# A change to a kernel

A Trainium2 kernel in raw Bass. Each change is traced through the code before it is run; then its result is given, and at the end why.

## The inputs

From the reference program:

~~~python
D_MODEL = 1024
BATCH = 1
SEQ = 256
DEPTH = 2
N_MIXERS = 2
HEAD_DIM = 64
N_HEADS = D_MODEL // HEAD_DIM
ATTN_WIDTH = N_HEADS * HEAD_DIM
ROPE_THETA = 10000.0
NORM_EPS = 1e-6
NSA_KV_HEADS = 2
NSA_GROUP = N_HEADS // NSA_KV_HEADS
NSA_KV_WIDTH = NSA_KV_HEADS * HEAD_DIM
NSA_BRANCHES = 3
CMP_LEN = 32
CMP_STRIDE = 16
CMP_HIDDEN = 256
SLC_LEN = 64
SLC_TOP = 16
WIN_LEN = 512
NSA_IN = ATTN_WIDTH + 6 * NSA_KV_WIDTH + ATTN_WIDTH + NSA_BRANCHES * N_HEADS
SLC_Q_BLOCK = 32
WIN_Q_BLOCK = 128
DIL_PATTERNS = ((128, 1), (512, 4), (2048, 16))
DIL_GROUP_HEADS = (N_HEADS - 2 * (N_HEADS // 3), N_HEADS // 3, N_HEADS // 3)
DIL_IN = 4 * ATTN_WIDTH
DIL_Q_BLOCK = 32
CHUNK = 64
Q_BLOCK = 128
NEG_INF = -1e30
LN_EPS = 1e-5
RMS_EPS = 1e-6
MLA_HEADS = 8
MLA_Q_RANK = 384
MLA_KV_RANK = 256
MLA_NOPE = 64
MLA_ROPE = 32
MLA_V = 64
SWA_HEADS = 8
SWA_KV_HEADS = 2
SWA_WINDOW = 128
SWA_LEFT_CHUNKS = SWA_WINDOW // CHUNK
FOX_HEADS = 8
CK_HEADS = 8
CK_LEFT_CHUNKS = 8
def setup_inputs(seed=0):
    out = dict(first_inputs(seed))
    for name, value in second_inputs(seed + 1).items():
        if name != "x":
            out[name + "_2"] = value
    return out
def setup_inputs(seed=0):
    import zlib
    import numpy as np
    out = dict(_drawn_inputs(seed))
    spreads = {}
    factors = {'norm_g': 4.83,
     'ada_b': 4.11,
     'nsa_pe_k': 8.0,
     'nsa_pe_v': 8.0,
     'nsa_ck_w1': 3.87,
     'nsa_ck_w2': 3.81,
     'ab_q_norm_2': 8.0,
     'ab_kv_norm_2': 8.0,
     'ab_sinks_2': 8.0,
     'cd_rel_bias_2': 7.991}
    for name, (base, spread) in spreads.items():
        noise = np.random.default_rng([zlib.crc32(name.encode()), seed]).standard_normal(out[name].shape)
        drawn = base * np.exp(spread * noise) if base else spread * noise
        out[name] = jnp.asarray(drawn.astype(out[name].dtype))
    for name, factor in factors.items():
        out[name] = (out[name] * factor).astype(out[name].dtype)
    return out
~~~

## The kernel

This version passes the check below. Parts that the changes do not touch are left out, as marked.

~~~python
from contextlib import ExitStack
import numpy as np
import concourse.bass as bass
from concourse import mybir
P = 128
D = 1024
T = 256
NT = T // P
KT = D // P
H = 16
DH = 64
HALF = DH // 2
SLOTS = 2
SLOT = 3072
ADA_W = 512
ADA_K = KT // 2
EARLY = (2, 0, 3, 1)
LATE_BLOCKS = ((0, 4), (0, 5), (1, 2), (1, 3), (1, 0), (1, 1), (1, 4), (1, 5))
LATE_NSA = 6
NSA_C, NSA_W = 8, 358
# ... lines 21 to 23 left out
OUT_C, OUT_W, OUT_K = 4, 512, KT // 2
LATE = len(LATE_BLOCKS)
# ... lines 26 to 58 left out
    def done(self, ins, sem=None):
# ... lines 60 to 69 left out
class Signals:
    def __init__(self, ctx, nc, stage, names):
        self.s = {n: ctx.enter_context(nc.semaphore(f"{stage}_{n}")) for n in names.split()}
# ... lines 73 to 79 left out
def two_stacks(nc, a, out):
    with ExitStack() as ctx:
        def sem(name):
            return ctx.enter_context(nc.semaphore(name))
        def stage(name, names):
            return Signals(ctx, nc, name, names)
        at_byte = [-(-nc.sbuf_base // 32) * 32]
        place = {}
        def sb(name, shape, dt=F32, over=None, skip=0):
            size = -(-4 * int(np.prod(shape[1:])) // 32) * 32
            if over is None:
                place[name] = at_byte[0]
                at_byte[0] += size
                assert at_byte[0] <= nc.sbuf_top, (name, at_byte[0], nc.sbuf_top)
            else:
                place[name] = place[over] + skip
            return nc.alloc_sbuf_tensor_at(name, list(shape), dt, offset=place[name])
# ... lines 97 to 99 left out
        hTh = sb("hTh", [P, KT, T], F32R)
# ... lines 101 to 106 left out
        wlo = [sb("wlo0", [P, SLOT], F32R), sb("wlo1", [P, SLOT], F32R, over="qT", skip=4 * SLOT)]
# ... lines 108 to 110 left out
        hidr = sb("hidr", [P, 2, 256], over="probT", skip=2048)
        sil = sb("sil", [P, 2, T], over="u")
        act = sb("act", [P, 2, T], over="u", skip=4 * 2 * T)
        acth = sb("acth", [P, 2, T], F32R, over="u", skip=8 * 2 * T)
        actl = sb("actl", [P, 2, T], F32R, over="u", skip=12 * 2 * T)
        hT2 = sb("hT2", [P, KT, 2, T], F32R, over="u", skip=16 * 2 * T)
        gsum = sb("gsum", [P, 2, T], over="u", skip=16 * 2 * T + 8 * KT * T)
        oTl = sb("oTl", [P, OUT_K, T], F32R, over="q2T", skip=4 * OUT_K * T)
        out_lo1 = sb("out_lo1", [P, OUT_K * OUT_W], F32R, over="rotk")
        out_hi3 = sb("out_hi3", [P, OUT_K * OUT_W], F32R, over="u")
        out_lo3 = sb("out_lo3", [P, OUT_K * OUT_W], F32R, over="u", skip=24576)
# ... lines 122 to 124 left out
        cTl = sb("cTl", [P, 5, T], F32R, over="mod0", skip=4 * 5 * T)
# ... lines 126 to 140 left out
        ones = sb("ones", [P, P])
# ... lines 142 to 153 left out
        G = [ctx.enter_context(nc.psum_tensor(f"G{i}", [P, 512], F32)) for i in range(4)]
        S = [ctx.enter_context(nc.psum_tensor(f"S{i}", [P, 512], F32)) for i in range(2)]
        TB = [ctx.enter_context(nc.psum_tensor(f"T{i}", [P, 512], F32)) for i in range(2)]
        SB = [S, G[0:2]]
# ... lines 158 to 174 left out
        q_gain, kv_gain = small[:, 0:384], small[:, 384:640]
        sinks, forget = small[:, 640:648], small[:, 648:656]
        csil = small[:, 656:656 + KT]
# ... lines 178 to 183 stand in the diff
        sc_flat = kT[:, 4:6, :].rearrange("p a t -> p (a t)")[:, 0:NT * H * NCMP]
        sc = sc_flat.rearrange("p (h n) -> p h n", n=NCMP)
# ... lines 186 to 188 left out
        landed = [sem(f"slot{i}_landed") for i in range(SLOTS)]
# ... lines 190 to 197 left out
        bias8_free = sem("bias8_free")
        dve_step, act_step, pool_step = sem("dve_step"), sem("act_step"), sem("pool_step")
# ... lines 200 to 206 stand in the diff
        out_ready, shared_ready, item_done = sem("out_ready"), sem("shared_ready"), sem("item_done")
        proj = {n: stage(n, "full taken") for n in ("nsa_in", "dil_in", "ab_in", "uq", "ukv", "cd_in")}
        outp = stage("outp", "full taken")
        ffn = [stage(f"ffn{i}", "gu_hi gu_lo dn_hi dn_lo gu_full gate_sum up_sum silu_done hidden high act_ready tiles alpha_set") for i in range(2)]
        att = stage("att", "scores maxes probs turns turned pv outs")
        nsa_s = stage("nsa", "pos_turned pos_taken cmp_copied cmp_sub cmp_summed kc_ready blocks hidden hidden_act hid_turned hid_taken hid8 kv_full kcT_ready vbd scored cmp_exp cmp_prob cmp_turned cmp_taken cmp_out cmp_added added rot_ready keys_ready gates_exp v_ready")
        dil_s = stage("dil", "rot_ready lse_in lse_out v_ready share gated")
        ab_s = stage("ab", "c_ready nope rot_ready v_ready squared sink_in sink_exp")
        cd_s = stage("cd", "f_in f_exp f_ln f_ready cum aug_ready v_ready")
# ... lines 216 to 224 left out
        for name, count in (("nsa_in", NSA_C), ("w1", 2), ("late", LATE_NSA + 2), ("nsa_out", OUT_C),
                            ("dil_in", 2 * DIL_C), ("late_gate", 2 * (LATE - LATE_NSA)), ("dil_out", OUT_C), ("ab_in", AB_C), ("uq", 1), ("ukv", 1),
# ... lines 227 to 229 left out
            if name not in ("w1", "late", "late_gate"):
# ... lines 231 to 235 left out
        late_item = [first["late"] + i for i in range(LATE_NSA + 2)] + [first["late_gate"] + i for i in range(2 * (LATE - LATE_NSA))]
        def shared_late(c):
            return 2 <= c < LATE_NSA
        def late_part(c, half):
            return 2 * c + half + 1 if c < 2 else c + 3 if c < LATE_NSA else LATE_NSA + 2 * (c - LATE_NSA) + half + 3
        near_raw = [sb("near0", [P, ADA_K, ADA_W], over="wlo0"), sb("near1", [P, ADA_K, ADA_W], over="hTh")]
        near = sb("near", [P, ADA_K, ADA_W], over="whi0")
        w1_early = [u[:, :, 1792:2816].rearrange("p t (k w) -> p t k w", k=4), tok[:].rearrange("p t (k w) -> p t k w", k=4)]
        w1_early_landed = [sem("w1_0_landed"), sem("w1_1_landed")]
        early_raw = [sb(f"early{i}", [P, ADA_K, ADA_W], over=o, skip=s)
                     for i, (o, s) in enumerate([("u", 8192 * q) for q in range(4)] * 2)]
        def out_high(item):
            half = OUT_K * OUT_W // 2
# ... lines 249 to 252 left out
        def out_low(item):
            half = OUT_K * OUT_W // 2
            part = (wlo[0], out_lo1, wlo[1], out_lo3)[item]
            return [part[:, 0:half], part[:, half:2 * half]]
        def out_tile(parts, k):
            return parts[k // 2][:, (k % 2) * OUT_W:(k % 2 + 1) * OUT_W]
        OUT_BANK = ((0, 1), (3, 2))
# ... lines 260 to 269 left out
        def wait_landed(eng, n, more=0):
            eng.wait_ge(landed[n % SLOTS], more * 16 + 16 * (n // SLOTS + 1))
# ... lines 272 to 279 left out
        NSA_OUT_LOW = LATE_NSA - 2 + OUT_QUARTERS - 1
        def split_done(name, item):
            return NSA_OUT_LOW + 2 * APART.index(name) + item + 1 + (1 if name == "cd_out" else 0)
# ... lines 283 to 288 left out
        def released(n):
            if n in late_item:
                return late["part"], late_item.index(n) + 1
# ... lines 292 to 303 left out
            if name in HALVED:
                return lo_done, part0[name] + 2 * m + 2
# ... lines 306 to 312 stand in the diff
            for half in range(half0, 2):
                n = late_item[late_part(c, half) - 1]
                wait_landed(pe, n)
                w = tiles_of(n, ADA_K, ADA_W)
# ... lines 317 to 333 stand in the diff
        SHARED = ("nsa_rot", "dil_rot", "ab_rot", "cd_rot")
        drawn0, drawn_n = {}, 0
        def plan_turn(name, groups, split=False):
            turns[name] = (groups, *turn_n, split)
            turn_n[0] += len(groups)
            turn_n[1] += sum(len(takes) for g, (_, takes) in enumerate(groups) if name not in SHARED or g % 2 == 0)
# ... lines 340 to 350 left out
        def turned_all(name):
            groups, _, t0, l0, split = turns[name]
            return (turn["low"], l0 + len(groups)) if split else (turn["taken"], t0 + sum(len(takes) for _, takes in groups))
# ... lines 354 to 356 left out
        def of_tile(groups, t):
            return [(g, group) for g, group in enumerate(groups) if t is None or g // TILE_GROUPS == t]
# ... lines 359 to 364 left out
        def turn_src(name, g, take):
            rows, cols, dst, n = take
            return turn_bank(name, g)[rows[0]:rows[1], cols[0]:cols[1]].rearrange("p (n c) -> p n c", n=n)[:, :, P - dst.shape[2]:]
        def turn_pe(pe, name, ready=None, tile=None, only=None):
            groups, _, t0, l0, split = turns[name]
            for g, (srcs, takes) in of_tile(groups, tile) if only is None else ((only, groups[only]),):
# ... lines 371 to 375 left out
                elif name not in SHARED and g >= 2 and turn_bank(name, g) is turn_bank(name, g - 2):
                    pe.wait_ge(*((turn["low"], l0 + g - 1) if split else (turn["taken"], t0 + (g - 1) * len(takes))))
                for n, (src, width) in enumerate(srcs):
                    ins = pe.transpose(turn_bank(name, g)[0:width, n * P:(n + 1) * P], src, ident)
                ins.then_inc(turn["turned"], 1)
        def turn_act(act_, name, tile=None, only=None):
            groups, g0 = turns[name][0:2]
            for g, (srcs, takes) in of_tile(groups, tile) if only is None else ((only, groups[only]),):
                if name in SHARED and g % 2 == 1:
                    continue
                act_.wait_ge(turn["turned"], g0 + g + 1)
                for take in takes:
                    act_.copy(take[2], turn_src(name, g, take)).then_inc(turn["taken"], 1)
# ... lines 389 to 394 left out
        def weave_turn(pe, name, k):
            if k >= 2:
                pe.wait_ge(woven["taken"], woven0[name] + k - 1)
            for b, (src, width) in enumerate(woven_groups[name][k][0]):
                ins = pe.transpose(G[3 - k % 2][0:width, b * P:(b + 1) * P], src, ident)
            ins.then_inc(woven["turned"], 1)
        def weave_draw(dve, name, k):
            dve.wait_ge(woven["turned"], woven0[name] + k + 1)
            rows, cols, dst, n = woven_groups[name][k][1][0]
            dve.tensor_copy(dst, G[3 - k % 2][rows[0]:rows[1], cols[0]:cols[1]].rearrange("p (n c) -> p n c", n=n)).then_inc(woven["taken"], 1)
        def turn_low(dve, name, tile=None, only=None):
            groups, _, t0, _, _ = turns[name]
            for g, (srcs, takes) in of_tile(groups, tile) if only is None else ((only, groups[only]),):
                dve.wait_ge(turn["taken"], t0 + g + 1)
                rows, cols, dst, n = takes[0]
# ... lines 410 to 434 left out
        turn_full = rows_to(hTh, blocks_of(tok))
        turn_resid = rows_to(hTh, blocks_of(x))
# ... lines 437 to 443 left out
        def att_pe(pe, name, behind=None, after=None, bank_free=None):
# ... lines 445 to 460 left out
            for p in range(pairs + 2):
                if p < pairs:
# ... lines 463 to 467 left out
                    for q, k, bank in two:
                        pe.matmul(bank[:, P:SW], q[:, P:T], k[:, 0:T], start=True, stop=True).then_inc(att["scores"], 1)
# ... lines 470 to 487 left out
        def att_dve(dve, tl, name, bias_of, scale_of, take, sink=None, between=None, behind=None):
# ... lines 489 to 491 left out
            for p in range(n // 2 + 2):
                for i in (2 * p, 2 * p + 1):
                    if i < n:
# ... lines 495 to 497 left out
                        s, bank, bias, h = scr[:, i % 4, :], SB[p % 2][i % 2], bias_of(i), i % H
# ... lines 499 to 509 left out
                if sink is not None and 2 * p < n and sink(2 * p) is not None:
                    rows = slice(2 * p, 2 * p + 2)
                    dve.wait_ge(att["maxes"], 2 * (b0 + 2 * p + 2))
                    done(TT(den[:, rows, :], negmax[:, rows, :], over(sinks[:, 2 * p - 8:2 * p - 6], 2, NT), ALU.add), ab_s["sink_in"])
                if p >= 2:
                    dve.wait_ge(att["pv"], b0 + 2 * p - 2)
                    o, jobs_of = att_outs(name, p - 2), slice(2 * p - 4, 2 * p - 2)
                    rows = slice((2 * p - 4) % H, (2 * p - 4) % H + 2)
                    summed = o[:, :, :, DH:DH + 1]
                    if sink is not None and sink(2 * p - 4) is not None:
                        dve.wait_ge(ab_s["sink_exp"], p - 5)
                        summed = den[:, rows, :].unsqueeze(3)
# ... lines 522 to 525 left out
        def att_act(act_, name, sink=lambda i: False, between=None, behind=None):
            n, b0 = len(att_jobs[name]), att_base[name]
            def copies(p):
                for j in (2 * p - 2, 2 * p - 1):
                    act_.wait_ge(att["turns"], b0 + j + 1)
                    if j >= 4:
                        act_.wait_ge(att["pv"], b0 + j - 3)
                    act_.copy(probT[:, j % 4, :], TB[j % 2][:, 0:SW]).then_inc(att["turned"], 1)
            for p in range(n // 2 + 1):
                if p == n // 2 - 1:
                    copies(p)
                for i in (2 * p, 2 * p + 1):
                    if i < n:
                        act_.wait_ge(att["maxes"], 2 * (b0 + i) + 2)
                        h, s = i % H, scr[:, i % 4, :]
                        act_.activation(s[:, 1:1 + P], s[:, 1:1 + P], ACT.Exp, bias=negmax[:, h, 0:1], scale=-1.0).then_inc(att["probs"], 1)
# ... lines 542 to 545 left out
                if p >= 1:
                    if p != n // 2 - 1:
                        copies(p)
                    if sink(2 * p - 2):
                        rows = slice(2 * p - 2, 2 * p)
                        act_.wait_ge(ab_s["sink_in"], p - 4)
                        act_.activation(den[:, rows, :], den[:, rows, :], ACT.Exp).then_inc(ab_s["sink_exp"], 1)
# ... lines 553 to 610 left out
        def _(sp):
            def fetch(n, src, cols):
                if n >= SLOTS:
                    sp.wait_ge(*released(n - SLOTS))
                sp.dma_start(slot_of(n, cols), src).then_inc(landed[n % SLOTS], 16)
            def group(name, srcs, cols):
# ... lines 617 to 619 left out
                if count > 2 * SLOTS:
                    with sp.Fori(1, count // SLOTS) as i:
                        for j in range(SLOTS):
# ... lines 623 to 625 left out
                            sp.dma_start(slot_of(n0 + j, cols), srcs[i * SLOTS + j]).then_inc(landed[(n0 + j) % SLOTS], 16)
# ... lines 627 to 630 left out
            for b, block_of in enumerate(EARLY):
                if b >= 2:
                    sp.wait_ge(early["part"], b - 1)
# ... lines 634 to 641 left out
            for half in range(2):
                at = slice(half * NSA_HALF, (half + 1) * NSA_HALF)
                sp.dma_start(third_raw[:, at], a["nsa_w_in"][2][:, at]).then_inc(landed[0], 16)
            def fetch_w1(i):
                sp.dma_start(w1_early[i], a["cmp_w1"][i].rearrange("p (t k w) -> p t k w", t=2, k=4)).then_inc(w1_early_landed[i], 16)
            for n in range(2, NSA_C):
                if n > 2:
                    fetch(n, a["nsa_w_in"][n], KT * NSA_W)
                if n == 2:
                    sp.wait_ge(early["full"], len(EARLY))
# ... lines 652 to 700 left out
        def _(pool):
            pool.memset(cb[:], 0.0).then_inc(consts_set, 1)
            pool.memset(mhalf[:], -0.5).then_inc(consts_set, 1)
            pool.memset(ones[:], 1.0).then_inc(consts_set, 1)
# ... lines 705 to 769 left out
            def high_quarter(quarter):
                n, w = first["nsa_out"], OUT_K * OUT_W // 4
                if quarter == 0:
                    pool.wait_ge(landed[n % 2], 16 * (n // 2 + 1))
# ... lines 774 to 785 left out
            def split_item(name):
                pool.wait_ge(used, split0[name] - 1)
                for item in range(2):
                    n = first[name] + item
                    pool.wait_ge(landed[n % 2], 16 * (n // 2 + 1))
# ... lines 791 to 854 left out
        def _(pe):
# ... lines 856 to 859 left out
            def gemm_chunk(name, st, m, j, w, n_k=KT, between=None):
                pe.wait_ge(lo_done, m * (2 if name in HALVED else 1) + (part0[name] + 1))
                wh, wl = (part[j % 2][:, 0:n_k * w].rearrange("p (k w) -> p k w", k=n_k) for part in (whi, wlo))
                for t in range(NT):
# ... lines 864 to 870 left out
                    ins.then_inc(st["full"] if t == 0 else used, 1)
# ... lines 872 to 875 left out
            def gemm(name, st, count, w, before, turn_name, ready, banks_free=None, between=None, behind=None):
# ... lines 877 to 894 left out
                chunk_part(0, 0, range(KT)).then_inc(st["full"], 1)
# ... lines 896 to 901 left out
                chunk_part(1, 0, range(turn_after, KT)).then_inc(st["full"], 1)
# ... lines 903 to 918 left out
            def wide(name, st, k0, k_n, w, free):
# ... lines 920 to 922 left out
                for t in range(NT):
                    for half in range(2):
# ... lines 925 to 929 left out
                        ins.then_inc(st["full"] if (t, half) != (1, 1) else used, 1)
# ... lines 931 to 989 left out
            def project_out(i, name, half_ready, all_ready, next_turn, next_ready, early=True):
                l0 = turns[f"o{i}"][3]
                def item(n, t, low_):
                    half, late_half = n // 2, n % 2
                    bank = G[OUT_BANK[half][t]]
# ... lines 995 to 1018 left out
                item(1, 0, 3).then_inc(outp["full"], 1)
                item(2, 0, 3)
                item(3, 0, 3).then_inc(outp["full"], 1)
                item(1, 1, 4).then_inc(outp["full"], 1)
# ... lines 1023 to 1025 left out
                item(3, 1, 4).then_inc(outp["full"], 1)
# ... lines 1027 to 1030 left out
            def first_products(c, t, half, k0=0, k1=KT // 2):
# ... lines 1032 to 1034 left out
                for k in range(half * KT // 2 + k0, half * KT // 2 + k1):
                    ins = split_products(G[2 * c + t][:, 0:NSA_W], hTh[:, k, t * P:(t + 1) * P], hTl[:, k, t * P:(t + 1) * P],
# ... lines 1037 to 1041 left out
            for b in range(len(EARLY)):
                bank = S[b % 2]
                for half in range(2):
                    pe.wait_ge(early_landed[2 * (b % 2) + half], 16 * (b // 2 + 1))
                    for k in range(ADA_K):
                        ins = pe.matmul(bank[32 * k:32 * k + 32, :], cb[:, half * ADA_K + k, :], early_raw[2 * b + half][:, k, :],
                                        start=(half == 0), stop=(half == 1))
                ins.then_inc(early["part"], 1)
                if b == 2:
                    first_products(0, 0, 0)
                elif b == 3:
# ... lines 1053 to 1055 left out
                pe.wait_ge(early["summed"], b + 1)
                at = EARLY[b] * ADA_W
                pe.matmul(early_bank[b][:], ones[:], mod0[:, at:at + ADA_W], start=True, stop=True).then_inc(early["full"], 1)
# ... lines 1059 to 1067 left out
                if b % 2 == 1:
                    for t in range(NT):
                        pe.wait_ge(early["taken"], 2 * (b // 2) + t + 1)
# ... lines 1071 to 1075 left out
            for m in range(NSA_C):
                if m >= 2:
                    pe.wait_ge(st["taken"], 2 * (m - 1))
                if m < 2:
                    first_products(m, 0, 1).then_inc(st["full"], 1)
# ... lines 1081 to 1156 left out
            def nsa_behind(p):
                if p == 0:
                    wait_turned(pe, "nsa_rot")
                    compressed_kv()
# ... lines 1161 to 1170 stand in the diff
                    if p == 2:
                        pe.wait_ge(nsa_s["cmp_sub"], 1)
# ... lines 1173 to 1191 stand in the diff
                wh, wl = (part[j][:, 0:DIL_K * DIL_W].rearrange("p (k w) -> p k w", k=DIL_K) for part in (whi, wlo))
                for k in range(DIL_K):
                    if t == 0 and k % 2 == 0:
                        pe.wait_ge(lo_done, m * 2 + (part0["dil_in"] + 1 + k // 2))
                    kk, ts = j * DIL_K + k, slice(t * P, (t + 1) * P)
                    ins = split_products(G[2 * block + t][:], hTh[:, kk, ts], hTl[:, kk, ts], wh[:, k, :], wl[:, k, :],
# ... lines 1198 to 1204 left out
            dil_item(1, 1, 0, 0).then_inc(st["full"], 1)
# ... lines 1206 to 1210 left out
            def dil_block(b, block):
                pe.wait_ge(st["taken"], b * 2 - 2)
                for j in range(2):
                    for t in range(NT):
# ... lines 1215 to 1217 left out
                        elif j == 1:
                            ins.then_inc(st["full"], 1)
# ... lines 1220 to 1227 left out
                turn_pe(pe, "dil_rot", rotated, only=g)
            pe.wait_ge(proj["dil_in"]["taken"], 2 * DIL_C)
# ... lines 1230 to 1240 stand in the diff
                if p == 2:
# ... lines 1242 to 1255 stand in the diff
            project_out(1, "dil_out", (out_ready, 3), (out_ready, 4), "x0", norm_tiles(2), early=False)
            def latents_turn():
# ... lines 1258 to 1299 left out
            def decay_behind(m):
                if m == CD_C - 1:
# ... lines 1302 to 1304 left out
                    pe.matmul(S[0][:, 8:16], ones[:], f[:, 0:8], start=False, stop=True).then_inc(cd_s["cum"], 1)
# ... lines 1306 to 1322 left out
        def _(sc_e):
# ... lines 1324 to 1329 left out
            def high(name, q, j, cols, halves=(0, 1)):
                n0, k0 = first[name], split0[name]
                n = n0 + j
                sc_e.wait_ge(landed[n % 2], q * 16 + 16 * (n // 2 + 1))
                early = name in ("dil_in", "ab_in") and isinstance(q, int) and (q, j) == (0, 0)
                if not early and (not isinstance(q, int) or k0 + 2 * q + j >= 2):
                    sc_e.wait_ge(used, q * 2 + (k0 + j - 1))
                raw = third_raw if name == "nsa_in" and (q, j) == (1, 0) else ring[:, n % 2, 0:cols]
                if name in HALVED:
                    for half in halves:
                        if early:
                            sc_e.wait_ge(used, k0 - (1 if (name, half) == ("ab_in", 1) else 2))
                        at = slice(half * cols // 2, (half + 1) * cols // 2)
                        sc_e.copy(whi[(k0 + j) % 2][:, at], raw[:, at]).then_inc(hi_done, 1)
                else:
                    sc_e.copy(whi[(k0 + j) % 2][:, 0:cols], raw).then_inc(hi_done, 1)
            def high_out(name, item, halves=(0, 1)):
                n = first[name] + item
                sc_e.wait_ge(landed[n % 2], 16 * (n // 2 + 1))
                raw, parts = ring[:, n % 2, 0:OUT_K * OUT_W], out_high(item)
                if item in (1, 3):
                    for half in halves:
                        at = half * OUT_K * OUT_W // 2
                        ins = sc_e.copy(parts[half], raw[:, at:at + OUT_K * OUT_W // 2])
                        if item == 3 or half == 1:
                            ins.then_inc(hi_done, 1)
                else:
                    sc_e.copy(whi[1][:, 0:OUT_K * OUT_W], raw).then_inc(hi_done, 1)
            def take_chunk(name, st, q, j, w, silu=False):
                at = q * (2 * w) + j * w
                for t in range(NT):
                    if t == 0:
                        sc_e.wait_ge(st["full"], q * 2 + j + 1)
# ... lines 1363 to 1367 left out
                    else:
                        sc_e.copy(dst, bank_of(name, j, t)[:, 0:w]).then_inc(st["taken"], 1)
            def project_in(name, turn_name, count, w, before_last=None, silu_from=None, behind=None):
# ... lines 1371 to 1378 left out
                else:
# ... lines 1380 to 1382 left out
                    row_squares(("dil_in", "ab_in").index(name), 1)
# ... lines 1384 to 1413 left out
            def early_high(j, half):
                n, at = first["cd_in"] + j, slice(half * KT * CD_W // 2, (half + 1) * KT * CD_W // 2)
                sc_e.wait_ge(landed[n % 2], 16 * (n // 2 + 1))
# ... lines 1417 to 1420 left out
                sc_e.copy(whi[j][:, at], ring[:, n % 2, at]).then_inc(hi_done, 1)
# ... lines 1422 to 1438 left out
            def take_wide(name, st, at, w, behind=None):
                for t in range(NT):
                    for half in range(2):
                        n = 2 * t + half
                        if n < 3:
                            sc_e.wait_ge(st["full"], n + 1)
                        else:
                            sc_e.wait_ge(used, split0[name] + 1)
                        sc_e.copy(u[:, t, at + half * w:at + (half + 1) * w], G[n][:, 0:w]).then_inc(st["taken"], 1)
                    if behind is not None:
                        behind(t)
            def ffn_act(name, turn_name, st):
                n0, k0 = first[name], split0[name]
                gu, dn = slice(0, 2 * KT * P), slice(2 * KT * P, 3 * KT * P)
                def high_gu(q, b, peeled=False):
                    sc_e.wait_ge(landed[b], q * 16 + 16 * (n0 // 2 + 1))
# ... lines 1455 to 1458 left out
                    sc_e.copy(whi[b][:, gu], ring[:, b, gu]).then_inc(st["gu_hi"], 1)
                def high_dn(q, b):
                    sc_e.wait_ge(used, q * 2 + (k0 + b - 1))
                    sc_e.copy(whi[b][:, dn], ring[:, b, dn]).then_inc(st["dn_hi"], 1)
# ... lines 1463 to 1465 left out
                def high_act(q, b):
                    sc_e.wait_ge(st["hidden"], q * 2 + b + 1)
                    sc_e.copy(acth[:, b, :], act[:, b, :]).then_inc(st["high"], 1)
# ... lines 1469 to 1493 left out
            def nsa_take(m):
# ... lines 1495 to 1498 left out
                for t in range(NT):
                    if t == 0:
                        sc_e.wait_ge(proj["nsa_in"]["full"], m + 1)
                    else:
                        sc_e.wait_ge(used, split0["nsa_in"] + m + 1)
                    bank, lo, hi = G[(m % 2) * 2 + t], max(z_lo, 0), min(z_hi, NSA_W)
                    if lo > 0:
                        sc_e.copy(u[:, t, at:at + lo], bank[:, 0:lo])
                    if hi < NSA_W:
                        sc_e.copy(u[:, t, at + hi:at + NSA_W], bank[:, hi:NSA_W])
                    sc_e.activation(u[:, t, at + lo:at + hi], bank[:, lo:hi], ACT.Silu).then_inc(proj["nsa_in"]["taken"], 1)
            def hidden_act(v):
                sc_e.wait_ge(nsa_s["hidden"], 2 * v + 2)
                sc_e.copy(hidr[:, v, :], S[v][:, 0:256]).then_inc(nsa_s["hidden_act"], 1)
            def first_high(c, half):
                if half == 0:
                    sc_e.wait_ge(w1_early_landed[c], 16)
                else:
                    sc_e.wait_ge(*((w1_early_landed[0], 32), (landed[1], 16))[c])
                at = slice(half * NSA_HALF, (half + 1) * NSA_HALF)
                sc_e.copy(whi[c][:, at], ring[:, c, at]).then_inc(hi_done, 1)
# ... lines 1520 to 1540 left out
            sc_e.copy(peT[:], TB[0][:, 0:32].rearrange("p (v c) -> p v c", v=2)).then_inc(nsa_s["pos_taken"], 1)
# ... lines 1542 to 1560 left out
            def late_copies(p):
                if p == 2:
                    sc_e.wait_ge(nsa_s["cmp_sub"], 1)
                    sc_e.activation(sc[:], sc[:], ACT.Exp).then_inc(nsa_s["cmp_exp"], 1)
# ... lines 1565 to 1577 stand in the diff
                    sc_e.wait_ge(near_landed[c % 2], 16 * (c // 2))
                    if c > 2:
                        sc_e.wait_ge(item_done, c - 2)
                sc_e.activation(near[:, k, :], near_raw[c % 2][:, k, :], ACT.Copy, scale=cb[:, k, 0:1]).then_inc(near_scaled, 1)
            def near_quarters(i):
                for c in range(2, LATE_NSA):
                    if 0 <= i - 2 * LATE_AT[c] + 4 < ADA_K:
# ... lines 1585 to 1590 stand in the diff
            def dil_high(b, j):
                high("dil_in", b, j, DIL_K * DIL_W)
            def dil_take(b, t, block, silu):
                if t == 0:
                    sc_e.wait_ge(proj["dil_in"]["full"], b + 1)
# ... lines 1596 to 1600 left out
                else:
                    sc_e.copy(dst, G[2 * block + t][:]).then_inc(proj["dil_in"]["taken"], 1)
# ... lines 1603 to 1619 left out
                    dil_high(b, j)
                    dil_take(b - 1, j, (b - 1) % 2, b - 1 >= z_from)
            for t in range(NT):
# ... lines 1623 to 1633 stand in the diff
            att_act(sc_e, "dil", between=lse_weights, behind=dil_copies)
            sc_e.wait_ge(dil_s["share"], 1)
            for g in range(3):
                cols = slice(offs[g] * DH, offs[g + 1] * DH)
                if g == 2:
                    turn_act(sc_e, "o1", only=0)
                    turn_act(sc_e, "o1", only=1)
                    sc_e.wait_ge(dil_s["gated"], 1)
                ins = sc_e.activation(tok[:, 1, cols], tok[:, 1, cols], ACT.Copy, scale=share[:, 1, g:g + 1])
                if g > 0:
                    ins.then_inc(shared_ready, 1)
            project_out(1, "dil_out", "dil")
            def latent_squares():
                sc_e.wait_ge(proj["ab_in"]["taken"], 4)
                for i, (lo, w) in enumerate(((0, 384), (384, 256))):
# ... lines 1649 to 1658 left out
            for t in range(NT):
                sc_e.copy(qcat[:, t, :].rearrange("p (h d) -> p h d", h=8)[:, :, 0:DH],
                         u[:, t, 1536:2304].rearrange("p (h d) -> p h d", h=8)[:, :, 0:DH]).then_inc(ab_s["nope"], 1)
            def keys_nope(t):
                sc_e.wait_ge(proj["ukv"]["taken"], 2 * t + 2)
                sc_e.copy(kcat[:, t, :].rearrange("p (h d) -> p h d", h=8)[:, :, 0:DH],
# ... lines 1665 to 1690 left out
        def _(dve):
# ... lines 1692 to 1707 left out
            def moments(src, t, pieces, layer_norm, eps):
                for c, piece in enumerate(src):
# ... lines 1710 to 1729 left out
            def ada_norm(i, mod, t):
# ... lines 1731 to 1736 left out
                for half, sig in enumerate((norm["half"], norm["ready"])):
# ... lines 1738 to 1750 left out
            def set_pair(p, o, summed, r):
                done(dve.reciprocal(r.unsqueeze(3), summed))
                dst = tok[:, :, 2 * p * DH:(2 * p + 2) * DH].rearrange("p t (j d) -> p j t d", j=2)
                done(TT(dst, o, over(r, 3, DH), ALU.mult), att["outs"])
            def set_gated(p, o, summed, r, sig=None):
                done(dve.reciprocal(r.unsqueeze(3), summed))
# ... lines 1757 to 1763 left out
            def low_out(name, item):
                n = first[name] + item
                part = part0[name] + item_part(name, item) + 1
                raw, hi, lo = ring[:, n % 2, 0:OUT_K * OUT_W], out_high(item), out_low(item)
                if item == 3:
                    for half in range(2):
                        at = half * OUT_K * OUT_W // 2
                        dve.wait_ge(hi_done, part + half)
                        TT(lo[half], raw[:, at:at + OUT_K * OUT_W // 2], hi[half].bitcast(F32), ALU.subtract).then_inc(lo_done, 1)
                else:
                    dve.wait_ge(hi_done, part)
                    TT(wlo[1][:, 0:OUT_K * OUT_W], raw, whi[1][:, 0:OUT_K * OUT_W].bitcast(F32), ALU.subtract).then_inc(lo_done, 1)
            def project_out(i, name, gatev, between, finish, turn_name, ahead=None):
# ... lines 1777 to 1784 left out
                def evict(n, t, half):
                    dve.wait_ge(outp["full"], 4 * i + n + 1)
# ... lines 1787 to 1905 left out
            def early_sum(b, meanwhile=None):
                dve.wait_ge(early["part"], b + 1)
                part = mod0[:, EARLY[b] * ADA_W:(EARLY[b] + 1) * ADA_W]
                TT(part, part, S[b % 2][:], ALU.add).then_inc(early["summed"], 1)
                if meanwhile is not None:
                    meanwhile()
                dve.wait_ge(early["full"], b + 1)
# ... lines 1913 to 1990 left out
            def compressed_kv():
                dve.wait_ge(nsa_s["kv_full"], 1)
                for g in range(2):
                    for odd in range(2):
                        rows = slice(odd * DH, (odd + 1) * DH)
                        done(dve.tensor_copy(kc2[rows, g, odd * NCMP:(odd + 1) * NCMP], G[3][rows, g * NCMP:(g + 1) * NCMP]), nsa_s["kcT_ready"])
# ... lines 1997 to 2026 left out
            def take_gated(p, o, summed, r):
                branch, q = 1 + p // (H // 2), p % (H // 2)
                done(dve.reciprocal(r.unsqueeze(3), summed))
# ... lines 2030 to 2040 left out
            def late_steps(i):
                if i % 2 == 1 and i // 2 in LATE_AT:
                    late_sum(dve, LATE_AT.index(i // 2), G[3])
                if i in (27, 29, 31):
                    low_quarter((i - 27) // 2)
            def low_quarter(quarter):
                n, w = first["nsa_out"], OUT_K * OUT_W // OUT_QUARTERS
                dve.wait_ge(*((hi_done, part0["nsa_out"] + 1) if quarter == 3 else (item_done, LATE_NSA - 2 + quarter + 1)))
# ... lines 2049 to 2052 left out
            def woven(p):
                if p == 0:
                    compressed_kv()
                elif p == 1:
                    compressed_max()
                elif p == 3:
                    compressed_prob()
                elif p in OUT_AT:
                    compressed_out(OUT_AT.index(p))
                elif p == 15:
# ... lines 2063 to 2066 left out
                elif p == H:
# ... lines 2068 to 2078 left out
            dve.wait_ge(hi_done, part0["nsa_out"] + 2)
            for half in range(2):
# ... lines 2081 to 2087 stand in the diff
                ada_norm(1, mod1, t)
            def behind_turns(low_of):
                def between(half):
# ... lines 2091 to 2099 left out
            group = [g for g, n in enumerate(group_heads) for _ in range(n)]
            late_sum(dve, LATE_NSA, G[3])
# ... lines 2102 to 2104 left out
            def group_weights(i):
                if i % 2 == 1 and i // 2 in LATE_DIL:
                    late_sum(dve, LATE_NSA + LATE_DIL.index(i // 2), G[3])
# ... lines 2108 to 2111 left out
            def dil_steps(p):
# ... lines 2113 to 2115 left out
                elif p == 7:
# ... lines 2117 to 2124 left out
            def weight_pair(p, summed):
                pair_ = by_pair[:, 2 * p:2 * p + 2, :]
                done(TT(pair_.unsqueeze(3), pair_.unsqueeze(3), summed, ALU.mult))
# ... lines 2128 to 2136 left out
            def take_shared(p, o, summed, r):
                if p >= H // 2 - 2:
                    weight_pair(p, summed)
# ... lines 2140 to 2143 left out
                set_gated(p, o, summed, r, dil_s["gated"] if p == H // 2 - 1 else None)
            dve.wait_ge(proj["dil_in"]["taken"], 2 * DIL_C)
            attention("dil", lambda i: table(f"dil{group[i]}"), take_shared, between=group_weights,
                      behind=dil_steps)
# ... lines 2148 to 2154 stand in the diff
                    low("ab_in", 0, 1, KT * AB_W, (1,))
                squared_var(1, t)
                dve.wait_ge(norm["rstd"], 2 * 2 + t + 1)
                for half, sig in enumerate((norm["half"], norm["ready"])):
# ... lines 2159 to 2170 left out
            for i, (lo, w, gain) in enumerate(latents):
# ... lines 2172 to 2258 left out
def shape_tables():
# ... lines 2260 to 2267 left out
    put("tri", np.triu(np.ones((P, P))))
# ... lines 2269 to 2336 left out
~~~

## The check

Each version is built for the chip and then run in the instruction-level simulator with its race detector on. The run must end, and the outputs must be finite and agree with the reference within bounds. A version can fail by a data race, a semaphore race, a deadlock, NaN or inf, wrong values, a read of memory that it has not written, or a refusal by the build. The simulator fills memory that was never written with NaN and refuses most reads of bytes that still belong to an earlier tile. The race detector takes semaphore waits and drains, with what follows from them, as order. Queue order serves between TensorE's matmuls and transposes, except in the row-tile case below; on another engine it does not order a compute instruction's write after an earlier compute instruction's read, whatever the distance. It also counts as data races, when nothing orders them, two engines on one PSUM bank and 32-partition quadrant, reads included; two matmuls from different row tiles of one tiling mode into one bank and quadrant; and two Pool instructions in which different Q7 cores both read or both write the same 16 partitions, the cores being counted from each operand's start partition. A wait on an engine's compute instruction covers its earlier compute instructions. Most reads of SBUF or PSUM bytes last written under another tensor's name are refused, padding included.

## Change 1, to the kernel above

~~~diff
--- before.py
+++ after.py
@@ -178,6 +178,8 @@
         mod1 = bias8
         third_raw = bias8[:, 0:KT * NSA_W]
         squares = glse[:, 7, 0:4]
+        late_rows01 = sb("late_rows", [P, 2, ADA_W], over="wlo0", skip=4 * OUT_K * OUT_W)
+        late_rows = (late_rows01[:, 0, :], late_rows01[:, 1, :], sb("late_rows2", [P, ADA_W], over="hTh")[:])
         a2 = u[:, 0, 2864:2864 + 4 * T].rearrange("p (v g t) -> p v g t", v=2, g=2)
         blkT = u[:, 1, 2864:2864 + 1024].rearrange("p (v c w) -> p v c w", v=2, c=16)
         vbd = rotk[0:8 * NCMP, :, 512:1024]
@@ -200,7 +202,7 @@
         early_landed = [sem(f"early{m}_landed") for m in range(4)]
         near_landed, near_scaled = [sem("near0_landed"), sem("near1_landed")], sem("near_scaled")
         gains_loaded = sem("gains_loaded")
-        early, late = stage("ada_early", "part summed full taken"), stage("ada_late", "part summed full taken")
+        early, late = stage("ada_early", "part summed full taken"), stage("ada_late", "part summed full taken landed")
         norm = stage("norm", "var rstd ready half resid squared meaned mean centered")
         turn = stage("turn", "turned taken low drawn")
         woven = stage("woven", "turned taken")
@@ -306,7 +308,7 @@
             return lo_done, part0[name] + m + 1
         def branch_out(q):
             return tmp[:, 1, (q % 2) * 256:(q % 2 + 1) * 256].rearrange("p (j t d) -> p j t d", j=2, t=NT)
-        OUT_AT, LATE_AT, LATE_DIL = (6, 8, 10, 12), (2, 4, 7, 9, 11, 13), (-1, 2)
+        OUT_AT, LATE_AT, FULL_AT, LATE_DIL = (6, 8, 10, 12), (2, 4, 7, 9, 11, 13), (9, 13), (-1, 2)
         late_dst = [(mod0 if stack == 0 else mod1)[:, b * ADA_W:(b + 1) * ADA_W] for stack, b in LATE_BLOCKS]
         def late_parts(pe, c, bank):
             half0 = 1 if shared_late(c) else 0
@@ -317,17 +319,26 @@
                 for k in range(ADA_K):
                     ins = pe.matmul(bank[32 * k:32 * k + 32, :], cb[:, half * ADA_K + k, :], w[:, k, :], start=(half == half0), stop=(half == 1))
                 ins.then_inc(late["part"], 1)
-        def late_full(pe, c, bank):
-            pe.wait_ge(late["summed"], c + 1)
-            pe.matmul(bank[:], ones[:], late_dst[c], start=True, stop=True).then_inc(late["full"], 1)
+        LATE_GROUPS = (range(0, 4), range(4, LATE_NSA), range(LATE_NSA, LATE))
+        def late_full(pe, n, bank):
+            pe.wait_ge(late["summed"], LATE_GROUPS[n][-1] + 1)
+            for j, c in enumerate(LATE_GROUPS[n]):
+                ins = pe.matmul(bank[32 * j:32 * j + 32, :], ones[:, 0:32], late_dst[c], start=True, stop=True)
+            ins.then_inc(late["full"], 1)
         def late_sum(dve, c, bank):
             dve.wait_ge(late["part"], late_part(c, 1))
             if shared_late(c):
                 dve.wait_ge(item_done, c - 1)
             dve.tensor_tensor(late_dst[c], late_dst[c], bank[:], ALU.add).then_inc(late["summed"], 1)
-        def late_take(act_, c, bank):
-            act_.wait_ge(late["full"], c + 1)
-            act_.copy(late_dst[c], bank[:]).then_inc(late["taken"], 1)
+        def late_take(act_, n, bank):
+            rows = 32 * len(LATE_GROUPS[n])
+            act_.wait_ge(late["full"], n + 1)
+            act_.copy(late_rows[n][0:rows, :], bank[0:rows, :]).then_inc(late["taken"], 1)
+        def late_spread(act_, n, k):
+            j, i = k // 4, k % 4
+            if k == 0:
+                act_.wait_ge(late["taken"], n + 1)
+            act_.dma_start(late_dst[LATE_GROUPS[n][j]][32 * i:32 * i + 32, :], late_rows[n][32 * j:32 * j + 32, :]).then_inc(late["landed"], 16)
         TILE_GROUPS = D // P // 4
         turns = {}
         turn_n = [0, 0, 0]
@@ -1161,10 +1172,11 @@
                 elif p == 1:
                     compressed_scores()
                 elif p == 5:
-                    pe.wait_ge(late["taken"], 2)
+                    pe.wait_ge(late["summed"], 2)
                     compressed_turn()
                 elif p in OUT_AT:
-                    pe.wait_ge(late["taken"], sum(at < p for at in LATE_AT))
+                    pe.wait_ge(late["summed"], sum(at < p for at in LATE_AT))
+                    pe.wait_ge(late["taken"], sum(at < p for at in FULL_AT))
                     compressed_out(OUT_AT.index(p))
                 elif p in LATE_AT:
                     c = LATE_AT.index(p)
@@ -1173,19 +1185,19 @@
                     else:
                         if p > OUT_AT[0]:
                             pe.wait_ge(nsa_s["cmp_summed"], sum(at < p for at in OUT_AT))
-                        pe.wait_ge(late["taken"], c)
+                        pe.wait_ge(late["summed"], c)
                     late_parts(pe, c, G[3])
                 elif p == H:
                     turn_half(0, 0, out_ready, 1)
             def nsa_after(p):
                 if p == 1:
                     compressed_scores_turn()
-                if p in LATE_AT:
-                    late_full(pe, LATE_AT.index(p), G[3])
+                if p in FULL_AT:
+                    late_full(pe, FULL_AT.index(p), G[3])
             pe.wait_ge(mod1_loaded, 16)
             pe.wait_ge(nsa_s["v_ready"], NT + 1)
             def late_all_taken():
-                pe.wait_ge(late["taken"], LATE_NSA)
+                pe.wait_ge(late["taken"], 2)
             att_pe(pe, "nsa", nsa_behind, nsa_after, late_all_taken)
             project_out(0, "nsa_out", (out_ready, 1), (out_ready, 2), "h1", norm_tiles(1))
             def dil_item(m, j, t, block):
@@ -1230,11 +1242,10 @@
             late_parts(pe, LATE_NSA, G[3])
             for g in range(2, 4):
                 turn_pe(pe, "dil_rot", rotated, only=g)
-            late_full(pe, LATE_NSA, G[3])
             wait_turned(pe, "dil_rot")
             def dil_behind(p):
                 if p == 0:
-                    pe.wait_ge(late["taken"], LATE_NSA + 1)
+                    pe.wait_ge(late["summed"], LATE_NSA + 1)
                 if p < 2:
                     weave_turn(pe, "dil", 2 * p)
                     weave_turn(pe, "dil", 2 * p + 1)
@@ -1242,14 +1253,14 @@
                     pe.wait_ge(woven["taken"], woven0["dil"] + 4)
                 if p in LATE_DIL:
                     c = LATE_NSA + LATE_DIL.index(p)
-                    pe.wait_ge(late["taken"], c)
+                    pe.wait_ge(late["summed"], c)
                     late_parts(pe, c, G[3])
             def dil_after(p):
-                if p in LATE_DIL:
-                    late_full(pe, LATE_NSA + LATE_DIL.index(p), G[3])
+                if p == LATE_DIL[1]:
+                    late_full(pe, 2, G[3])
             pe.wait_ge(dil_s["v_ready"], NT + 1)
             def gate_taken():
-                pe.wait_ge(late["taken"], LATE)
+                pe.wait_ge(late["taken"], 3)
             att_pe(pe, "dil", dil_behind, dil_after, gate_taken)
             keep_busy(2, G[1])
             pe.wait_ge(shared_ready, 1)
@@ -1565,13 +1576,14 @@
                 if p == 5:
                     sc_e.wait_ge(nsa_s["cmp_turned"], 1)
                     sc_e.copy(pcT[:], G[3][0:8 * NCMP, :].rearrange("p (b c) -> p b c", b=4)).then_inc(nsa_s["cmp_taken"], 1)
-                if p in LATE_AT:
-                    late_take(sc_e, LATE_AT.index(p), G[3])
+                if p in FULL_AT:
+                    late_take(sc_e, FULL_AT.index(p), G[3])
                 if p == H:
                     sc_e.wait_ge(hi_done, part0["nsa_out"] + 1)
                     high_out("nsa_out", 1, (0,))
                     turn_act(sc_e, "o0", only=0)
                     turn_act(sc_e, "o0", only=1)
+                    sc_e.wait_ge(late["landed"], 64 * LATE_NSA)
                     high_out("nsa_out", 1, (1,))
             def near_scale(c, k):
                 if k == 0:
@@ -1585,6 +1597,11 @@
                         near_scale(c, i - 2 * LATE_AT[c] + 4)
             def item_quarters(i):
                 near_quarters(i)
+                for k in (2 * i - 40, 2 * i - 39):
+                    if 0 <= k < 16:
+                        late_spread(sc_e, 0, k)
+                    elif 16 <= k < 24:
+                        late_spread(sc_e, 1, k - 16)
             sc_e.wait_ge(used, split0["nsa_in"] + NSA_C)
             att_act(sc_e, "nsa", between=item_quarters, behind=late_copies)
             project_out(0, "nsa_out", "nsa")
@@ -1623,11 +1640,13 @@
                 dil_take(DIL_C - 1, t, (DIL_C - 1) % 2, True)
             sc_e.activation(gate[:, 0, 0:1], gate[:, 0, 0:1], ACT.Exp)
             turn_act(sc_e, "dil_rot")
-            late_take(sc_e, LATE_NSA, G[3])
             def dil_copies(p):
-                if p in LATE_DIL:
-                    late_take(sc_e, LATE_NSA + LATE_DIL.index(p), G[3])
+                if p == LATE_DIL[1]:
+                    late_take(sc_e, 2, G[3])
             def lse_weights(i):
+                for k in (2 * i - 12, 2 * i - 11):
+                    if 0 <= k < 8:
+                        late_spread(sc_e, 2, k)
                 if i == H - 1:
                     sc_e.wait_ge(dil_s["lse_in"], 1)
                     sc_e.activation(lse[:, 0, :], lse[:, 0, :], ACT.Exp).then_inc(dil_s["lse_out"], 1)
@@ -2081,7 +2100,7 @@
                 at = slice(half * OUT_K * OUT_W // 2, (half + 1) * OUT_K * OUT_W // 2)
                 ins = TT(out_low(1)[half], ring[:, (first["nsa_out"] + 1) % SLOTS, at], out_high(1)[half].bitcast(F32), ALU.subtract)
             ins.then_inc(lo_done, 1)
-            dve.wait_ge(late["taken"], LATE_NSA)
+            dve.wait_ge(late["landed"], 64 * LATE_NSA)
             def norm_1(t):
                 if t == 1:
                     low("dil_in", 0, 1, DIL_K * DIL_W, (1,))
@@ -2148,7 +2167,7 @@
             turn_low(dve, "o1", only=0)
             share_group(2)
             turn_low(dve, "o1", only=1)
-            dve.wait_ge(late["taken"], LATE)
+            dve.wait_ge(late["landed"], 64 * LATE)
             g_final = next_vec()
             def norm_2(t):
                 if t == 1:
~~~

### Trace

1. Hunks in order.
- Names: `late_rows01` over `wlo0` skip 8192, `late_rows2` over `hTh`.
- `late` gains semaphore `landed`.
- `FULL_AT = (9, 13)` is added.
- `late_full`, `late_take` and the new `late_spread` work per group, on G[3], `late_rows` and `late_dst`.
- PE NSA waits move from `taken` to `summed`, with full sums at p = 9 and 13.
- PE dil: the full sum of item 6 goes, and one remains at p = 2.
- ACT NSA: takes at 9 and 13, a `landed` wait before the second half of `high_out("nsa_out", 1, ...)`, and 24 DMAs from `item_quarters`.
- ACT dil: one take and 8 DMAs from `lse_weights`.
- DVE: two waits become `landed` 384 and 512.

2. Sizes. `wlo0` is 3072 floats, 12288 bytes. `late_rows01` starts at 4·4·512 = 8192 and holds 2·512·4 = 4096 bytes, ending at 12288. `near0` takes bytes 0 to 8192, and `out_low(0)` takes floats 0:2048, so neither meets it. `late_rows2` is bytes 0 to 2048 of `hTh`. One `hTh` block is 256·4 = 1024 bytes, so these are `hTh` blocks 0 and 1, all columns. No space is added.

3. Are the matmuls legal? `ones[:, 0:32]` gives 32 output rows, at partitions 0, 32, 64, 96 for j = 0..3. The contraction is over all 128 rows, so only the column tile changes, and the outputs sit in different quadrants of G[3]. `late_parts` already writes `bank[32 * k:32 * k + 32, :]`. Each `start=True` clears its own quadrant only, as the Trainium skill's PSUM page gives the zero region. Each block's column sum appears on 32 equal rows, which is what the spread needs.

4. Does the spread cover every row? Group 0: k = 0..15, j = k//4 is 0..3, i = k%4 is 0..3, so 16 DMAs fill four blocks of 128 rows. Groups 1 and 2 take 8 each. `late_take` writes 128, 64 and 64 rows, and the DMAs read rows up to 128, 64 and 64 under the same names. All source bytes are written first.

5. Counts. Groups 0 and 1 add 24·16 = 384 = 64·6; group 2 brings 512 = 64·8. Group 2's DMAs follow `taken` 3, which follows PE's `full` 3, which follows `summed` 8 from DVE, after DVE's 384 wait. No later increment can fill the first wait.

6. Trip timing in NSA, with 32 jobs (two branches of 16 heads). In `item_quarters`, i = 20 gives k = 0, 1; i = 27 gives 14, 15; i = 28 gives 16, 17; i = 31 gives 22, 23. The take of group 0 is at p = 9 (i = 18, 19) and of group 1 at p = 13, before i = 28. The DMAs wait `late["taken"]` at k = 0 of each group, so the ACT copies are complete. ACT's 384 wait is at p = 16, after all issues. No cycle appears there.

7. Does G[3] stay ordered? At p = 4, `late_parts` 1 waits `summed` 1, DVE's read. At p = 7 and 9 it waits `summed` 2 and 3, plus `cmp_summed`. At p = 9 the full sum waits `summed` 4. At p = 10 `compressed_out` waits `taken` 1, ACT's read, and p = 11 follows on PE. At p = 12 `summed` is 5, at p = 13 the full sum waits 6, and `late_all_taken` waits 2. Each bank reuse follows its reader.

8. Is `late_dst` safe under the DMA? PE reads it in `late_full`, ACT's take waits `full`, and the DMA waits `taken`. DVE's write is behind `summed`. DVE's later reads follow `landed`. Closed for the destination side.

9. Group 0 and 1 sources. `wlo0` bytes 8192 to 12288 are read by DMAs up to their landing. ACT waits `landed` 384 before `high_out("nsa_out", 1, (1,))`, whose half is 1024 floats, the size of that tail; `out_high`'s body is left out. The source is released there by a wait on ACT itself, and later writers on DVE also wait 384.

10. Dil phase. G[3]: `late_parts` 6, then PE waits `summed` 7 at p = 0 before the woven turns; at p = 2 it waits `woven["taken"]` 4 and `summed` 7, then the full sum waits 8. `late_take` 2 is in `dil_copies(2)`, and the DMAs go out at i = 6..9 (k = 0..7), p = 3 and 4. The write to `late_rows2` follows `full` 3, after PE's last `dil_in` reads of `hTh`. Sound so far.

11. Who next writes `hTh` blocks 0 and 1, and has group 2 landed by then? After `att_act(sc_e, "dil", ...)`, ACT waits `dil_s["share"]`, scales, and runs `turn_act(sc_e, "o1", only=0)` and `only=1`, each copying into `take[2]`. The printed plans are `turn_full = rows_to(hTh, blocks_of(tok))` and `turn_resid` on x. The attention outputs are in `tok`, scaled there just before the turn, so the printed high destination for turned `tok` is `hTh`. The `plan_turn` call for "o1" is left out. Both turns precede the third column group (columns 704 up), so they fit the first four blocks, which include 0 and 1.

12. Does any wait close it? The only printed wait for `landed` 512 is DVE's, after `turn_low(dve, "o1", only=1)`, and `turn_low` itself waits `turn["taken"]` from those very ACT copies. So DVE's wait comes after the write. `share` and `gated` are DVE signals sent before that wait. `taken` 3 covers the copy into `late_rows2`, not the DMA's read. The Trainium skill's DMA page states that only the full semaphore increment shows a DMA has finished; ACT's issue order gives nothing. In NSA the ACT wait of step 9 exists; in dil its like is missing.

13. Weighing. Arithmetic, counts, banks and destinations close. The open access is ACT's "o1" turn into `hTh` against the DMA reads of `late_rows2` in the same bytes, with no printed order. It rests on the left-out plan placing "o1" in `hTh`, which the printed `turn_full` supports. The forecast is a data race there; if "o1" turns elsewhere, the version would pass.

Verdict before the run: it fails with a data race (chance of passing: 36 in 100).

### Result

The version failed with a data race.

~~~text
RaceCondition: Single-core race (core 0)
WRITE(hTh_52) without proper synchronization with prior op READ(late_rows2_109) that updates ada_late_landed to 448, but this WRITE only waited on ada_late_landed >= 384. The prior op is SDMA packets on HWDGE queue of Activation (qActDynamicHW) engines 0,1,2,3,4,5,6,7,8,9,10,11,12,13,14,15 (#39 on engine 0).
Prior Instruction I-5377 : ACT DMACopy out=[dt.float32@bias8_80_set+296960:[[3072, 32], [1, 512]]] in=[dt.float32@late_rows2_109_set:[[512, 32], [1, 512]]] queue=qActDynamicHW mode=Copy oob_is_err=True cce_op=AluOpType.bypass single_packet=False ant_dge_precooked=False  update:S[ada_late_landed]+=16
Current Instruction I-5448 : ACT TensorCopy wait:S[turn_turned]>=29 out=[dt.float32r@hTh_52_set:[[2048, 128], [256, 4], [1, 128]]] in=[dt.float32@S0_set:[[512, 128], [1, 512]]]  update:S[turn_taken]++1
~~~

## Why change 1 failed

Another version passed the same check. Against the failing version:

~~~diff
--- before.py
+++ after.py
@@ -1655,6 +1655,7 @@
             for g in range(3):
                 cols = slice(offs[g] * DH, offs[g + 1] * DH)
                 if g == 2:
+                    sc_e.wait_ge(late["landed"], 64 * LATE)
                     turn_act(sc_e, "o1", only=0)
                     turn_act(sc_e, "o1", only=1)
                     sc_e.wait_ge(dil_s["gated"], 1)
~~~

The change puts `late_rows2` over `hTh`, and `late_spread(sc_e, 2, k)` issues eight DMAs on ACT's queue that read it, each adding 16 to `late["landed"]`. Later on ACT, at `g == 2`, `turn_act(sc_e, "o1", only=0)` copies S[0] into `hTh`, over the same bytes. The copy's printed wait is only `turn_turned` >= 29.

The last order ACT holds on `landed` is the NSA wait for `64 * LATE_NSA` = 384. Group 2 raises the count from 384 to 512 in steps of 16; the read named in the message brings 448, the fourth of the eight. DVE's wait for `64 * LATE` = 512 stands after `turn_low(dve, "o1", only=1)`, so it follows ACT's copy and cannot hold it back.

The deciding rule comes from the DMA skill page: only the full semaphore increment shows that a DMA is done, and issue order on a queue does not. The message applies it.

The repair's `sc_e.wait_ge(late["landed"], 64 * LATE)` before both turns makes every group 2 read finish first; it cures the race. On a chip nothing orders the copy after the DMA reads, so a late read could put turned `tok` values into the modulation rows. The distance makes this unlikely to be seen; not run.

The trace in hindsight. Steps 11 and 12 decided it: the "o1" copies write `hTh`, and ACT has no wait for `landed` 512 before them. Step 11 inferred the destination from `turn_full`, since the `plan_turn` call is left out; the message's write to `hTh_52`, four blocks of 128 columns, settles it. Step 9 rested on the left-out body of `out_high`.

Step 10's "i = 6..9 (k = 0..7), p = 3 and 4" holds: k = 2i - 12 and 2i - 11 give k = 0 to 7 for i = 6 to 9, and with i in (2p, 2p + 1) p = 3 covers 6 and 7, p = 4 covers 8 and 9.

To carry over. When a buffer that a DMA reads is laid over another tensor, find the next writer of those bytes and check that its own engine waits, directly or through a chain, for the DMA's full completion count before the write.
